# A change to a kernel

A Trainium2 kernel in Tile. Each change is traced through the code before it is run; then its result is given, and at the end why.

## The inputs

From the reference program:

~~~python
D_MODEL = 1024
BATCH = 1
SEQ = 512
DEPTH = 2
RET_HEADS = 4
RET_DK = 128
RET_DV = 128
FOX_HEADS = 8
FOX_DH = 64
D_FF = 2816
CHUNK = 128
Q_BLOCK = 128
ROPE_BASE = 10000.0
EPS = 1e-6
RET_QK = RET_HEADS * RET_DK
RET_V = RET_HEADS * RET_DV
FOX_W = FOX_HEADS * FOX_DH
IN_SPLITS = (RET_QK, RET_QK, RET_V, RET_V, FOX_W, FOX_W, FOX_W, FOX_HEADS, D_MODEL, D_MODEL)
IN_COLS = sum(IN_SPLITS)
BLOCK = 128
NORM_EPS = 1e-6
SWA_WINDOW = 128
SWA_HEADS = 4
SWA_KV_HEADS = 2
SWA_HEAD_DIM = 64
CONV_WIDTH = 256
CONV_K = 3
MLA_HEADS = 4
MLA_Q_RANK = 256
MLA_KV_RANK = 128
MLA_NOPE_DIM = 64
MLA_ROPE_DIM = 32
MLA_V_DIM = 64
ROPE_THETA = 10000.0
SB_HEADS = 4
SB_HEAD_DIM = 64
GROUP_WIDTH = 256
N_GROUPS = 4
D_MIX = GROUP_WIDTH * N_GROUPS
A_Q = SWA_HEADS * SWA_HEAD_DIM
A_KV = SWA_KV_HEADS * SWA_HEAD_DIM
SB_W = SB_HEADS * SB_HEAD_DIM
D_IN = int(sum(IN_SIZES))
SPLIT_IDX = [int(v) for v in np.cumsum(IN_SIZES)[:-1]]
_drawn_inputs = setup_inputs
def setup_inputs(seed=0):
    out = dict(first_inputs(seed))
    for name, value in second_inputs(seed + 1).items():
        if name != "x":
            out[name + "_2"] = value
    return out
def setup_inputs(seed=0):
    import zlib
    import numpy as np
    out = dict(_drawn_inputs(seed))
    spreads = {}
    factors = {'ret_norm': 3.362,
     'norm_ffn2': 2.733,
     'attn_sinks_2': 8.0,
     'conv_b_2': 8.0,
     'mla_q_norm_2': 5.922,
     'mla_kv_norm_2': 3.596}
    for name, (base, spread) in spreads.items():
        noise = np.random.default_rng([zlib.crc32(name.encode()), seed]).standard_normal(out[name].shape)
        drawn = base * np.exp(spread * noise) if base else spread * noise
        out[name] = __import__('jax').numpy.asarray(drawn.astype(out[name].dtype))
    for name, factor in factors.items():
        out[name] = (out[name] * factor).astype(out[name].dtype)
    return out
~~~

## The kernel

This version passes the check below. Parts that the changes do not touch are left out, as marked.

~~~python
from contextlib import ExitStack
import numpy as np
import concourse.bass as bass
import concourse.tile as tile
from concourse import mybir
from concourse._compat import with_exitstack
F32 = mybir.dt.float32
F32R = mybir.dt.float32r
I32 = mybir.dt.int32
AF = mybir.ActivationFunctionType
ALU = mybir.AluOpType
AX = mybir.AxisListType
PSUM = bass.MemoryType.PSUM
P = 128
S = 512
D = 1024
NK = 8
NF = 22
EPS = 1e-6
NEG = -1.0e30
SMALL = {}
# ... lines 22 to 44 left out
N_SMALL = _small_layout()
# ... lines 46 to 50 left out
def weave(main, fill, ratio):
    acc = 0.0
    for _ in main:
        acc += ratio
        while acc >= 1.0:
            acc -= 1.0
            if next(fill, None) is None:
                acc = -1e9
    drain(fill)
def drain(gen):
    for _ in gen:
        pass
def chain(*gens):
    for g in gens:
        yield from g
class Net:
    def __init__(self, ctx, tc, a):
# ... lines 68 to 70 left out
        self.cp = en(tc.tile_pool(name="const", bufs=1))
        self.xp = en(tc.tile_pool(name="xp", bufs=1))
        self.xgp = en(tc.tile_pool(name="xgp", bufs=16))
# ... lines 74 to 76 left out
        self.tp = en(tc.tile_pool(name="tp", bufs=6))
        self.rp = en(tc.tile_pool(name="rp", bufs=1))
        self.sp = en(tc.tile_pool(name="sp", bufs=2))
        self.ps = en(tc.tile_pool(name="ps", bufs=4, space=PSUM))
# ... lines 81 to 86 left out
        self.one = self.onesf[:, 0:1]
    def constants(self):
# ... lines 89 to 91 left out
        self.smul = cp.tile([P, P], F32, name="smul")
# ... lines 93 to 102 left out
    def t(self, name="t"):
        return self.tp.tile([P, S], F32, tag="t", name=name)
    PS_BUFS = {"mm": 3, "s": 2, "tp": 2, "pv": 1}
    def pst(self, tag, name="ps"):
        return self.ps.tile([P, S], F32, tag=tag, bufs=self.PS_BUFS[tag], name=name)
    def mmps(self):
        return self.pst("mm", "mmps")
    def col(self, name, i):
        o, _ = SMALL[name]
# ... lines 112 to 115 left out
    def weights(self, src, n=1024):
        nc = self.nc
        raw = self.wr.tile([P, WC], F32, tag="raw", name="wraw")
        nc.sync.dma_start(out=raw[:, :n], in_=src)
        m = n // 2
        halves = []
        for i in range(2):
            r = raw[:, i * m:i * m + m]
            hi = self.wh.tile([P, WC // 2], F32R, tag="hi", name="whi")[:, :m]
            nc.scalar.copy(hi, r)
            lo = self.wl.tile([P, WC // 2], F32R, tag="lo", name="wlo")[:, :m]
            nc.vector.tensor_tensor(out=lo, in0=r, in1=hi.bitcast(F32), op=ALU.subtract)
            halves.append((hi, lo))
        def get(c, w):
            hi, lo = halves[c // m]
            c %= m
            return hi[:, c:c + w], lo[:, c:c + w]
        return get
    def acc(self, out, items, start=True, stop=True):
        mm = self.nc.tensor.matmul
        n = len(items)
        for i, (lh, ll, rh, rl) in enumerate(items):
            mm(out, lhsT=lh, rhs=rh, start=start and i == 0, stop=False)
            mm(out, lhsT=lh, rhs=rl, start=False, stop=False)
            mm(out, lhsT=ll, rhs=rh, start=False, stop=stop and i == n - 1)
    def split(self, hi, lo, src):
        self.nc.scalar.copy(hi, src)
        self.nc.vector.tensor_tensor(out=lo, in0=src, in1=hi.bitcast(F32), op=ALU.subtract)
    def split_scaled(self, hi, lo, src, scale):
        self.nc.scalar.activation(hi, src, AF.Copy, scale=scale)
        self.nc.vector.scalar_tensor_tensor(out=lo, in0=src, scalar=scale, in1=hi.bitcast(F32),
                                            op0=ALU.mult, op1=ALU.subtract)
    def rsqrt(self, out, ms, n):
        nc = self.nc
        y = self.sp.tile([P, 16], F32, tag="ny", name="ny")[:, :n]
        b = self.sp.tile([P, 16], F32, tag="nb", name="nb")[:, :n]
        nc.vector.tensor_scalar(out=y.bitcast(I32), in0=ms.bitcast(I32), scalar1=-0.5, scalar2=1597463007.0,
                                op0=ALU.mult, op1=ALU.add)
        for it in range(3):
            nc.vector.tensor_tensor(out=b, in0=y, in1=y, op=ALU.mult)
            nc.vector.scalar_tensor_tensor(out=b, in0=b, scalar=-0.5, in1=ms, op0=ALU.mult, op1=ALU.mult)
            nc.vector.scalar_tensor_tensor(out=out if it == 2 else y, in0=b, scalar=1.5, in1=y,
                                           op0=ALU.add, op1=ALU.mult)
    def colsum(self, out, sq):
        for j in range(4):
            self.nc.tensor.matmul(out[:, j:j + 1], lhsT=sq[:, 128 * j:128 * j + 128], rhs=self.one,
                                  start=True, stop=True)
    def bcast(self, out_ps, r):
        for j in range(4):
            self.nc.tensor.transpose(out_ps[:, 128 * j:128 * j + 128], r[:, j:j + 1].to_broadcast([P, P]), self.identf)
    def smallcol(self, tag, n=4):
        return self.sp.tile([P, n], F32, tag=tag, name=tag)
    def norm_begin(self):
        self.xg = []
        self.sq = None
        self.sq2 = None
    def norm_tile(self, k, gain, second=None):
        hi = self.xgp.tile([P, S], F32R, tag="xg", name="xh")
        lo = self.xgp.tile([P, S], F32R, tag="xg", name="xl")
        self.split_scaled(hi, lo, self.x[k], gain)
        self.xg.append((hi, lo))
        self.sq = self.add_square(self.sq, self.x[k])
        if second is not None:
            self.sq2 = self.add_square(self.sq2, self.x[k], scale=second)
    def add_square(self, acc, src, scale=1.0):
        nc = self.nc
        if acc is None:
            acc = self.t("sqa")
            nc.scalar.activation(acc, src, AF.Square, scale=scale)
            return acc
        q = self.t("sq")
# ... lines 187 to 193 stand in the diff
        ms = self.smallcol("ms")
# ... lines 195 to 200 stand in the diff
        self.bcast(b, r)
        t = (pool or self.rp).tile([P, S], F32, tag=tag, name=tag)
        self.nc.scalar.copy(t, b)
        return t
    def norm_end(self):
        self.rs = self.rs_from(self.sq, D, "rs")
# ... lines 207 to 214 stand in the diff
    def ffn(self, w_in, w_out, next_gain, last=False, first=False):
# ... lines 216 to 229 stand in the diff
                        self.constants()
                    self.norm_end()
                    rsb = self.rsb
                t1 = self.t("t1")
                nc.vector.tensor_tensor(out=t1, in0=pa, in1=rsb, op=ALU.mult)
                nc.scalar.activation(t1, t1, AF.Silu)
                t2 = self.t("t2")
                nc.vector.tensor_tensor(out=t2, in0=pb, in1=rsb, op=ALU.mult)
                nc.vector.tensor_tensor(out=t2, in0=t1, in1=t2, op=ALU.mult)
                hi = up.tile([P, S], F32R, tag="u", bufs=2 * NF, name="uh")
# ... lines 240 to 247 left out
            for m in range(8):
                ps = self.mmps()
                for k in range(NF):
                    if n % 8 == 0:
                        wt = self.weights(w_out[n // 8])
                    self.acc(ps, [wt(128 * (n % 8), 128) + us[k]], start=k == 0, stop=k == NF - 1)
                    n += 1
                nc.vector.scalar_tensor_tensor(out=self.x[m], in0=ps, scalar=0.5, in1=self.x[m], op0=ALU.mult, op1=ALU.add)
                if last:
# ... lines 257 to 262 stand in the diff
        if bias is not None:
            nc.vector.tensor_tensor_reduce(out=t, in0=ps, in1=bias, scale=1.0, scalar=-3.0e38, op0=ALU.add, op1=ALU.max, accum_out=mx)
            src = t
        else:
            nc.vector.tensor_reduce(out=mx, in_=ps, axis=AX.X, op=ALU.max)
            src = ps
        sm = self.sp.tile([P, 1], F32, tag="sm", bufs=4, name="sm")
# ... lines 270 to 276 stand in the diff
        T = {}
        def place(e, i):
            key, o = ((("a", e), 0), (("m",), 256 * e), (("a", e), 128), (("b", e), 0))[i]
            if key not in T:
                T[key] = prob()
            return T[key][:, o:o + 128 * (i + 1)]
        def logits(i):
            n = 128 * (i + 1)
            sc = [self.pst("s", "sc")[:, :n] for _ in range(2)]
            ops = []
# ... lines 287 to 296 left out
        def bank(kb, half, pv):
            qs = [i for i in (2 * half, 2 * half + 1) if i >= kb]
            w = 128 * len(qs)
            tp = self.pst("tp", "ptp")[:, :2 * w]
# ... lines 301 to 306 left out
            vh, vl = v_of(kb)
            o3 = pv.rearrange("p (e c) -> p e c", e=2)[:, :, 256 - w:]
            h3, l3 = (v.rearrange("p (e c) -> p e c", e=2) for v in (hi, lo))
            self.acc(o3, [(vh, vl, h3, l3)], start=kb == 0, stop=kb == 2 * half + 1)
        for half in range(2):
# ... lines 312 to 314 left out
            pv = self.pst("pv", "pv")
# ... lines 316 to 319 left out
    def mix(self, l, next_gain):
        nc, a = self.nc, self.a
        xg = self.xg
        w = a["mix_w"][l]
        C = {"rq": 0, "rk": 4, "rg": 8, "fq": 12, "fk": 16, "gr": 20, "gf": 28}
        with self.tc.tile_pool(name="mix", bufs=1) as mp:
            BUFS = {"A": 10, "c": 2, "v": 8, "qk": 10, "pt": 8, "raw": 8, "gt": 4}
# ... lines 327 to 346 left out
            rs, rsb = self.rs, self.rsb
# ... lines 348 to 373 left out
            cs = mt("A", F32, "cosr")
# ... lines 375 to 461 left out
            yt = {}
            def fox_attn(p):
                bias = []
# ... lines 465 to 486 left out
            def gate(nm, m, tile_of):
                ps = self.proj(w[C[nm] + m], xg)
                g = tile_of()
                nc.vector.tensor_tensor(out=g, in0=ps, in1=rsb, op=ALU.mult)
                nc.scalar.activation(g, g, AF.Tanh, scale=0.5)
                gates[nm, m] = g
                yield 1
            drain(ret_proj(0))
            drain(ret_proj(1))
            weave(chain(*(ret_attn(h) for h in range(2))), chain(ret_proj(2), ret_proj(3)), 0.4)
            weave(chain(*(ret_attn(h) for h in range(2, 4))), chain(ret_gate(0), ret_gate(1)), 0.3)
            drain(chain(ret_gate(2), ret_gate(3)))
            drain(chain(fv_proj(0), fv_proj(1), ret_norm(), fox_proj(0), fox_proj(1)))
# ... lines 500 to 503 left out
            drain(gate("gf", 0, lambda: self.t("g")))
            for i in range(8):
                src = raw[i] if i < 4 else yt[i - 4]
# ... lines 507 to 510 left out
            for m in range(8):
                for nm in ("gr", "gf"):
                    if (nm, m) not in gates:
                        drain(gate(nm, m, lambda: self.t("g")))
                th = [gates["gr", m], gates["gf", m]]
                wo = self.weights(a["mix_o"][l][m])
                pr = self.mmps()
# ... lines 518 to 532 left out
    def reduce_angle(self, ang, shape_of):
        nc = self.nc
        k, kh = shape_of(F32, "k"), shape_of(F32R, "kh")
        khf = kh.bitcast(F32)
        two_pi = 2.0 * np.pi
        c1 = round(two_pi * 2 ** 9) / 2 ** 9
        c2 = round((two_pi - c1) * 2 ** 21) / 2 ** 21
        c3 = two_pi - c1 - c2
        for _ in range(2):
            nc.vector.tensor_scalar(out=k, in0=ang, scalar1=1.0 / two_pi, scalar2=12582912.0, op0=ALU.mult, op1=ALU.add)
            nc.vector.tensor_scalar(out=k, in0=k, scalar1=12582912.0, scalar2=None, op0=ALU.subtract)
            nc.vector.tensor_copy(kh, k)
            nc.vector.tensor_tensor(out=k, in0=k, in1=khf, op=ALU.subtract)
            for c in (c1, c2, c3):
                for v in (khf, k):
                    nc.vector.scalar_tensor_tensor(out=ang, in0=v, scalar=-float(c), in1=ang, op0=ALU.mult, op1=ALU.add)
        lim = 3.1415925
        nc.vector.tensor_scalar(out=ang, in0=ang, scalar1=lim, scalar2=-lim, op0=ALU.min, op1=ALU.max)
    def trig(self, cos, sin, ang):
        nc = self.nc
        nc.scalar.activation(cos, ang, AF.Abs)
        nc.vector.tensor_scalar(out=cos, in0=cos, scalar1=-1.0, scalar2=float(np.pi / 2), op0=ALU.mult, op1=ALU.add)
        nc.scalar.activation(cos, cos, AF.Sin)
# ... lines 556 to 577 stand in the diff
        self.sink = hp.tile([P, 4, 16], F32, name="sink")
        nc.vector.tensor_tensor(out=self.sink, in0=pf.unsqueeze(2).to_broadcast([P, 4, 16]),
                                in1=frq[:, 0:16].unsqueeze(1).to_broadcast([P, 4, 16]), op=ALU.mult)
        self.reduce_angle(self.sink, lambda dt, n: hp.tile([P, 4, 16], dt, name=n))
        self.trig(self.cosk, self.sink, self.sink)
    def hybrid(self, l, hp, rbp, out):
        nc, a = self.nc, self.a
        xg = self.xg
        w = a["hyb_w"][l]
        ident = self.r["ident"]
        mm = nc.tensor.matmul
        C = {"cq": 0, "ckv": 2, "aq": 3, "ak": 5, "dq": 6, "dk": 8, "bb": 10, "bc": 12, "bx": 14, "gate": 16}
        BUFS = {"qk": 14, "v": 10, "y": 8, "pt": 6, "pr": 8}
        def ht(tag, dt=F32R, name=None):
            return hp.tile([P, S], dt, tag=tag, bufs=BUFS[tag], name=name or tag)
        def latent(i0, n, gains):
            res, sq = [], None
            for i in range(n):
                ps = self.proj(w[i0 + i], xg)
                hi, lo = ht("qk"), ht("qk")
                self.split_scaled(hi, lo, ps, self.col(gains, i))
                res.append((hi, lo))
                sq = self.add_square(sq, ps)
            return res, sq
        cq, sqq = latent(C["cq"], 2, f"nq{l}")
        if l == 0:
            rs0 = self.rs_from(self.sq, D, "rs0")
            cs = self.pst("tp", "cs1")
# ... lines 606 to 613 left out
            rsb = self.bc_sbuf(rs)
        else:
            self.norm_end()
            rs, rsb = self.rs, self.rsb
# ... lines 618 to 628 left out
        dv = [(ht("v"), ht("v")) for _ in range(2)]
        kr = self.t("kr")[:, :128].rearrange("p (j c) -> p j c", j=4)
        for tt in range(4):
            sl = slice(128 * tt, 128 * tt + 128)
            self.split_scaled(avh[:, sl], avl[:, sl], kvb[tt][:, 0:128], rs[:, tt:tt + 1])
            c = slice(256 * (tt % 2), 256 * (tt % 2) + 256)
            self.split_scaled(dv[tt // 2][0][:, c], dv[tt // 2][1][:, c], kvb[tt][:, 128:384], rs[:, tt:tt + 1])
# ... lines 636 to 638 left out
        k1, k2 = kr[:, :, 0:16], kr[:, :, 16:32]
        for o, u, v, op in ((ko[:, :, 0:16], k1, k2, ALU.subtract), (ko[:, :, 16:32], k2, k1, ALU.add)):
            nc.vector.tensor_tensor(out=kt, in0=v, in1=self.sink, op=ALU.mult)
            nc.vector.tensor_tensor(out=o, in0=u, in1=self.cosk, op=ALU.mult)
            nc.vector.tensor_tensor(out=o, in0=o, in1=kt, op=op)
# ... lines 644 to 650 stand in the diff
        r2 = self.smallcol("r2")
        nc.vector.tensor_tensor(out=r2, in0=rs, in1=rs, op=ALU.mult)
        ms = self.smallcol("ms8", 8)
        for i, width in enumerate((256, 128)):
            nc.vector.scalar_tensor_tensor(out=ms[:, 4 * i:4 * i + 4], in0=cs[:, 4 * i:4 * i + 4], scalar=1.0 / width, in1=r2,
                                           op0=ALU.mult, op1=ALU.mult)
        nc.vector.tensor_scalar(out=ms, in0=ms, scalar1=EPS, scalar2=None, op0=ALU.add)
        rl = self.smallcol("rl", 8)
        self.rsqrt(rl, ms, 8)
        for i in range(2):
            nc.vector.tensor_tensor(out=rl[:, 4 * i:4 * i + 4], in0=rl[:, 4 * i:4 * i + 4], in1=rs, op=ALU.mult)
        rqb = self.bc_sbuf(rl[:, 0:4], "rsb2", rbp)
# ... lines 663 to 669 stand in the diff
            nc.vector.tensor_tensor(out=g, in0=ps, in1=rsb, op=ALU.mult)
            th = self.t("th")
            tanhs.append(nc.scalar.activation(th, g, AF.Tanh, scale=0.5))
# ... lines 673 to 689 stand in the diff
            if scale == 1.0:
                nc.vector.tensor_tensor(out=t, in0=ps, in1=rsb, op=ALU.mult)
            else:
                nc.vector.scalar_tensor_tensor(out=t, in0=ps, scalar=scale, in1=rsb, op0=ALU.mult, op1=ALU.mult)
            hi, lo = ht("qk"), ht("qk")
            self.split(hi, lo, t)
            return hi, lo
        aq = [scaled(w[C["aq"] + j], 1.0) for j in range(2)]
        akh, akl = scaled(w[C["ak"]], 1.0)
        sk = self.cols(f"snk{l}")
        sk8 = self.smallcol("sk8")
        nc.vector.tensor_scalar(out=sk8, in0=sk, scalar1=8.0, scalar2=None, op0=ALU.mult)
        def swa():
            ya = hp.tile([P, 2, S], F32, tag="ya", bufs=1, name="ya")
            for i in range(4):
                n = 256 if i else 128
                qs = slice(128 * i, 128 * i + 128)
                ks = slice(128 * (i + 1) - n, 128 * (i + 1))
                prs = []
                for g in range(2):
                    bs = slice(64 * g, 64 * g + 64)
                    sc = self.pst("s", "asc")
                    for j in range(2):
                        mm(sc[:, 256 * j:256 * j + n], lhsT=ident, rhs=self.r["swa"][:, 256 - n:256], start=j == 0, stop=False)
                    for j in range(2):
                        self.acc(sc[:, 256 * j:256 * j + n], [(aq[j][0][bs, qs], aq[j][1][bs, qs], akh[bs, ks], akl[bs, ks])],
# ... lines 716 to 718 left out
                    sm = self.sp.tile([P, 2], F32, tag="asm", bufs=4, name="asm")
                    es = self.sp.tile([P, 2], F32, tag="aes", bufs=4, name="aes")
                    nc.vector.tensor_reduce(out=mx, in_=sc3, axis=AX.X, op=ALU.max)
                    nc.vector.tensor_tensor(out=mx, in0=mx, in1=sk8[:, 2 * g:2 * g + 2], op=ALU.max)
                    nc.vector.tensor_scalar(out=mx, in0=mx, scalar1=-0.125, scalar2=None, op0=ALU.mult)
                    pr = ht("pr", F32)
                    for j in range(2):
                        nc.scalar.activation(pr[:, 256 * j:256 * j + n], sc[:, 256 * j:256 * j + n], AF.Exp, bias=mx[:, j:j + 1],
                                             scale=0.125, accum_out=sm[:, j:j + 1])
                    nc.vector.tensor_tensor(out=es, in0=mx, in1=sk[:, 2 * g:2 * g + 2], op=ALU.add)
                    nc.scalar.activation(es, es, AF.Exp)
# ... lines 730 to 737 stand in the diff
                for c in range(n // 128):
                    tp = self.pst("tp", "atp")
                    for h in range(4):
                        o = 256 * (h % 2) + 128 * c
                        nc.tensor.transpose(tp[:, 128 * h:128 * h + 128], prs[h // 2][:, o:o + 128], self.identf)
                    hi, lo = ht("pt"), ht("pt")
                    self.split(hi, lo, tp)
                    kb = i + 1 - n // 128 + c
                    ks = slice(128 * kb, 128 * kb + 128)
                    self.acc(pv, [(avh[:, ks], avl[:, ks], hi, lo)], start=c == 0, stop=c == n // 128 - 1)
                    yield 1
                for g in range(2):
                    bs = slice(64 * g, 64 * g + 64)
                    nc.scalar.copy(ya[bs, :, qs], pv[bs, 256 * g:256 * g + 256].rearrange("p (j c) -> p j c", j=2))
            group(0, [ya[:, 0], ya[:, 1]])
        mla = {}
        def mla_values():
            mla["uq"] = self.weights(a["hyb_uq"][l], 768)
            wkv = self.weights(a["hyb_ukv"][l], 512)
            mv = [(ht("v"), ht("v")) for _ in range(2)]
            for half in range(2):
                ps = self.mmps()
                for e in range(2):
                    sl = slice(256 * half + 128 * e, 256 * half + 128 * e + 128)
                    self.acc(ps[:, 256 * e:256 * e + 256], [(ckv[0][0][:, sl], ckv[0][1][:, sl]) + wkv(256, 256)])
                for e in range(2):
                    c = slice(256 * e, 256 * e + 256)
                    tt = 2 * half + e
                    self.split_scaled(mv[half][0][:, c], mv[half][1][:, c], ps[:, c], rl[:, 4 + tt:5 + tt])
            mla["v"] = mv
            for p in range(2):
                kps = self.mmps()
                self.acc(kps, [wkv(128 * p, 128) + ckv[0]])
# ... lines 771 to 800 stand in the diff
            def evac(half, pv):
                for e in range(2):
                    nc.scalar.copy(yt[rows(e), 256 * half:256 * half + 256], pv[rows(e), 256 * e:256 * e + 256])
            def v_of(kb):
                c = 256 * (kb % 2) + 128 * p
                hi, lo = mla["v"][kb // 2]
                return hi[:, c:c + 128], lo[:, c:c + 128]
            yield from self.causal_pair(
                lambda e, q: tuple(v[0:96, q] for v in mla["q", 2 * p + e]),
                lambda e, n: tuple(v[0:96, :n] for v in mla["k", 2 * p + e]),
                v_of, 96.0 ** -0.5, None, lambda: ht("pr", F32), lambda: ht("pt"), evac)
        dqk = {}
        def stick_proj(p):
            dqk["q", p] = scaled(w[C["dq"] + p], 0.125)
            yield 1
            dqk["k", p] = scaled(w[C["dk"] + p], 1.0)
# ... lines 817 to 877 stand in the diff
            u = self.t("cu")
            nc.vector.tensor_tensor(out=u, in0=ps, in1=rsb, op=ALU.mult)
            nc.vector.tensor_tensor(out=u, in0=u, in1=rsb, op=ALU.mult)
            yield 1
# ... lines 882 to 888 stand in the diff
            yield 1
            ps = self.proj(w[C["bb"] + i], xg)
            nc.vector.tensor_tensor(out=u, in0=ps, in1=rsb, op=ALU.mult)
# ... lines 892 to 930 stand in the diff
            os_.append(o)
        pb = self.bc_sbuf(self.rs_from(sq, D, "rsp"))
        if l == 0:
            self.norm_begin()
        for k in range(NK):
# ... lines 936 to 947 left out
def tile_kernel(ctx: ExitStack, tc: tile.TileContext, a: dict, out: bass.AP):
# ... lines 949 to 953 left out
    with tc.tile_pool(name="hyb", bufs=1) as hp, tc.tile_pool(name="rbp", bufs=2) as rbp:
# ... lines 955 to 969 left out
def _rope_table():
    half = 64
    inv = np.power(10000.0, -np.arange(0, 128, 2).astype(np.float64) / 128).astype(np.float32)
    ang = (np.arange(S, dtype=np.float32)[None, :] * inv[:, None]).astype(np.float64)
# ... lines 974 to 996 left out
def _layout(inp):
# ... lines 998 to 1022 left out
    sm = np.zeros((P, N_SMALL), np.float32)
# ... lines 1024 to 1035 left out
    order = np.concatenate([np.arange(64) + 64 * h for h in (0, 2, 1, 3)])
    full = np.concatenate([order, np.arange(256, 1024)])
    for l in range(2):
# ... lines 1039 to 1043 left out
        put(f"cw{l}", colsof(f["conv_w_2"][l].reshape(-1)))
        put(f"cb{l}", colsof(f["conv_b_2"][l]))
        put(f"snk{l}", f["attn_sinks_2"][l][None, :])
    w = f["w_in_2"]
    names = ("aq", "ak", "av", "bb", "bc", "bx", "cq", "ckv", "kr", "dq", "dk", "dv", "gate")
    o = np.cumsum([0, 256, 128, 128, 256, 256, 256, 256, 128, 32, 256, 256, 256, 1024])
    part = {n: w[:, :, o[i]:o[i + 1]] for i, n in enumerate(names)}
    part["aq"] = part["aq"][:, :, order]
    part["gate"] = part["gate"][:, :, full]
# ... lines 1053 to 1064 stand in the diff
    frq[:, 0:16] = fr
    frq[:, 16] = np.tile(fr, 8)
    frq[:, 17] = np.tile(np.repeat([-1.0, 1.0], 16), 4)
    a["frq"] = frq
    a["small"] = sm
    a["cst"] = _consts()
    return a
_OUT = ((NK, P, S), "float32")
# ... lines 1073 to 1087 left out
~~~

## The check

Each version is built for the chip and then run in the instruction-level simulator with its race detector on. The run must end, and the outputs must be finite and agree with the reference within bounds. A version can fail by a data race, a semaphore race, a deadlock, NaN or inf, wrong values, a read of memory that it has not written, or a refusal by the build. The simulator fills memory that was never written with NaN and refuses most reads of bytes that still belong to an earlier tile. Tile gives a tile its slot at its first write; tiles of one tag take their slots in the order in which the code first writes them, while other ready work may be reordered; a deadlock over slots is found when the kernel is built.

## Change 1, to the kernel above

~~~diff
--- before.py
+++ after.py
@@ -187,7 +187,7 @@
         nc.scalar.activation(q, src, AF.Square, scale=scale)
         nc.gpsimd.tensor_tensor(out=acc, in0=acc, in1=q, op=ALU.add)
         return acc
-    def rs_from(self, sq, width, tag):
+    def rs_from(self, sq, width, tag, times=None):
         nc = self.nc
         cs = self.pst("tp", "cs")
         self.colsum(cs, sq)
@@ -195,6 +195,8 @@
         nc.vector.tensor_scalar(out=ms, in0=cs[:, 0:4], scalar1=1.0 / width, scalar2=EPS, op0=ALU.mult, op1=ALU.add)
         r = self.smallcol(tag)
         self.rsqrt(r, ms, 4)
+        if times is not None:
+            nc.vector.tensor_scalar(out=r, in0=r, scalar1=times, scalar2=None, op0=ALU.mult)
         return r
     def bc_sbuf(self, r, tag="rsb", pool=None):
         b = self.pst("pv", "bc")
@@ -207,8 +209,8 @@
         self.rsb = self.bc_sbuf(self.rs)
     def items(self, w, xs, base=0):
         return [w(base + 128 * k, 128) + xs[k] for k in range(len(xs))]
-    def proj(self, src, xs=None):
-        w = self.weights(src)
+    def proj(self, src, xs=None, w=None):
+        w = w or self.weights(src)
         ps = self.mmps()
         self.acc(ps, self.items(w, xs or self.xg))
         return ps
@@ -216,14 +218,18 @@
         nc = self.nc
         with self.tc.tile_pool(name="ffn", bufs=1) as up:
             us = []
+            w0 = None
             if first:
                 self.norm_begin()
                 for k in range(NK):
                     nc.sync.dma_start(out=self.x[k], in_=self.a["xT"][k])
+                    if k == 0:
+                        w0 = self.weights(w_in[0])
+                for k in range(NK):
                     self.norm_tile(k, self.col("nf10", k))
             xg = self.xg
             for i in range(NF):
-                pa = self.proj(w_in[2 * i], xg)
+                pa = self.proj(w_in[2 * i], xg, w0 if i == 0 else None)
                 pb = self.proj(w_in[2 * i + 1], xg)
                 if i == 0:
                     if first:
@@ -257,6 +263,11 @@
                     self.norm_tile(m, self.gfp[:, m:m + 1], self.col("nfin", m))
                 else:
                     self.norm_tile(m, next_gain(m))
+    def scale_rows(self, t, r, on_act):
+        if on_act:
+            self.nc.scalar.activation(t, t, AF.Copy, scale=r)
+        else:
+            self.nc.vector.tensor_scalar(out=t, in0=t, scalar1=r, scalar2=None, op0=ALU.mult)
     def softmax(self, ps, t, scale, bias=None):
         nc = self.nc
         mx = self.sp.tile([P, 1], F32, tag="mx", bufs=4, name="mx")
@@ -270,7 +281,7 @@
         nc.vector.tensor_scalar(out=mx, in0=mx, scalar1=-scale, scalar2=None, op0=ALU.mult)
         nc.scalar.activation(t, src, AF.Exp, bias=mx, scale=scale, accum_out=sm)
         nc.vector.reciprocal(out=sm, in_=sm)
-        nc.vector.tensor_scalar(out=t, in0=t, scalar1=sm, scalar2=None, op0=ALU.mult)
+        self.scale_rows(t, sm, bias is None)
     def causal_pair(self, q_of, k_of, v_of, scale, bias, prob, ptile, evac):
         nc = self.nc
         mm = nc.tensor.matmul
@@ -556,22 +567,20 @@
         nc.scalar.activation(sin, ang, AF.Sin)
     def rope_tables(self, hp):
         nc, a = self.nc, self.a
-        R = slice(64, 96)
         frq = hp.tile([P, 18], F32, name="frq")
-        nc.scalar.dma_start(out=frq, in_=a["frq"])
+        nc.sync.dma_start(out=frq, in_=a["frq"])
         pi = self.t("pi")
-        nc.scalar.dma_start(out=pi[R].bitcast(I32), in_=a["posb"])
-        cq = hp.tile([P, S], F32, name="cosq")
-        self.cosq, self.krf = cq[R], cq[0:32]
-        self.sinq = hp.tile([P, S], F32, name="sinq")[R]
+        nc.sync.dma_start(out=pi.bitcast(I32), in_=a["posb"])
+        self.cosq = hp.tile([P, S], F32, name="cosq")
+        self.sinq = hp.tile([P, S], F32, name="sinq")
         ang = self.sinq
-        nc.vector.tensor_copy(ang, pi[R].bitcast(I32))
-        nc.vector.tensor_scalar(out=ang, in0=ang, scalar1=frq[R, 16:17], scalar2=None, op0=ALU.mult)
-        self.reduce_angle(ang, lambda dt, n: self.tp.tile([P, S], dt, tag="t", name=n)[R])
+        nc.vector.tensor_copy(ang, pi.bitcast(I32))
+        nc.vector.tensor_scalar(out=ang, in0=ang, scalar1=frq[:, 16:17], scalar2=None, op0=ALU.mult)
+        self.reduce_angle(ang, lambda dt, n: self.tp.tile([P, S], dt, tag="t", name=n))
         self.trig(self.cosq, self.sinq, ang)
-        nc.vector.tensor_scalar(out=self.sinq, in0=self.sinq, scalar1=frq[R, 17:18], scalar2=None, op0=ALU.mult)
+        nc.vector.tensor_scalar(out=self.sinq, in0=self.sinq, scalar1=frq[:, 17:18], scalar2=None, op0=ALU.mult)
         pc = hp.tile([P, 4], I32, name="pc")
-        nc.scalar.dma_start(out=pc, in_=a["posc"])
+        nc.sync.dma_start(out=pc, in_=a["posc"])
         pf = hp.tile([P, 4], F32, name="pf")
         nc.vector.tensor_copy(pf, pc)
         self.cosk = hp.tile([P, 4, 16], F32, name="cosk")
@@ -644,7 +653,8 @@
         krp = self.pst("tp", "krp")
         for tt in range(4):
             nc.tensor.transpose(krp[0:32, 128 * tt:128 * tt + 128], ko[:, tt], self.identf)
-        nc.scalar.copy(self.krf, krp[0:32])
+        krf = self.t("krf")
+        nc.scalar.copy(krf[0:32], krp[0:32])
         cs = self.pst("tp", "cs2")
         self.colsum(cs[:, 0:4], sqq)
         self.colsum(cs[:, 4:8], sqkv)
@@ -663,7 +673,6 @@
         rkvb = self.bc_sbuf(rl[:, 4:8], "rsb2", rbp)
         y = [None] * 8
         tanhs = []
-        gms = self.smallcol("gms", 16)
         def gate(i):
             ps = self.proj(w[C["gate"] + i], xg)
             g = self.t("g")
@@ -673,17 +682,24 @@
             y[i] = ht("y", F32)
             nc.vector.scalar_tensor_tensor(out=y[i], in0=th, scalar=1.0, in1=g, op0=ALU.add, op1=ALU.mult)
             yield 1
+        zs = {}
         def group(gi, ts):
             sq = None
-            for i, t in enumerate(ts):
+            for t in ts:
                 sq = self.add_square(sq, t)
-            cs = self.pst("tp", "gcs")
-            self.colsum(cs, sq)
-            nc.vector.tensor_scalar(out=gms[:, 4 * gi:4 * gi + 4], in0=cs[:, 0:4], scalar1=1.0 / 256, scalar2=EPS,
-                                    op0=ALU.mult, op1=ALU.add)
             for i, t in enumerate(ts):
                 i += 2 * gi
                 nc.vector.scalar_tensor_tensor(out=y[i], in0=t, scalar=self.col(f"ngrp{l}", i), in1=y[i], op0=ALU.mult, op1=ALU.mult)
+            r = self.rs_from(sq, 256, "gr", 0.5)
+            b = self.pst("tp", "gbc")
+            self.bcast(b, r)
+            for i in (2 * gi, 2 * gi + 1):
+                nc.vector.tensor_tensor(out=y[i], in0=y[i], in1=b, op=ALU.mult)
+        def operand(gi):
+            for i in (2 * gi, 2 * gi + 1):
+                hi, lo = [self.xgp.tile([P, S], F32R, tag="xg", name="zh") for _ in range(2)]
+                self.split(hi, lo, y[i])
+                zs[i] = (hi, lo)
         def scaled(src, scale):
             ps = self.proj(src, xg)
             t = self.t("pq")
@@ -730,8 +746,7 @@
                     nc.vector.tensor_tensor(out=sm, in0=sm, in1=es, op=ALU.add)
                     nc.vector.reciprocal(out=sm, in_=sm)
                     for j in range(2):
-                        nc.vector.tensor_scalar(out=pr[:, 256 * j:256 * j + n], in0=pr[:, 256 * j:256 * j + n],
-                                                scalar1=sm[:, j:j + 1], scalar2=None, op0=ALU.mult)
+                        self.scale_rows(pr[:, 256 * j:256 * j + n], sm[:, j:j + 1], True)
                     prs.append(pr)
                     yield 1
                 pv = self.pst("pv", "apv")
@@ -771,30 +786,38 @@
                 for e in range(2):
                     t = self.t("mk")
                     nc.vector.tensor_tensor(out=t[0:64], in0=kps[64 * e:64 * e + 64], in1=rkvb[64 * e:64 * e + 64], op=ALU.mult)
-                    nc.gpsimd.tensor_copy(t[64:96], self.krf)
+                    nc.gpsimd.tensor_copy(t[64:96], krf[0:32])
                     kh, kl = ht("qk"), ht("qk")
                     self.split(kh[0:96], kl[0:96], t[0:96])
                     mla["k", 2 * p + e] = kh, kl
             yield 1
-        R = slice(64, 96)
         swap = list(range(16, 32)) + list(range(16))
-        def mla_query(h):
+        def mla_rope():
             ps = self.mmps()
-            self.acc(ps[0:96], [mla["uq"](384 * k + 96 * h, 96) + cq[k] for k in range(2)])
-            t = self.t("mq")
-            nc.vector.tensor_tensor(out=t[0:96], in0=ps[0:96], in1=rqb[0:96], op=ALU.mult)
-            sw = self.t("msw")
-            nc.vector.stream_shuffle(out=sw[R], in_=t[R], mask=swap)
-            nc.vector.tensor_tensor(out=sw[R], in0=sw[R], in1=self.sinq, op=ALU.mult)
-            nc.vector.tensor_tensor(out=t[R], in0=t[R], in1=self.cosq, op=ALU.mult)
-            nc.vector.tensor_tensor(out=t[R], in0=t[R], in1=sw[R], op=ALU.add)
-            qh, ql = ht("qk"), ht("qk")
-            self.split(qh[0:96], ql[0:96], t[0:96])
-            mla["q", h] = qh, ql
+            self.acc(ps, [mla["uq"](384 * k + 256, 128) + cq[k] for k in range(2)])
+            t, sw = self.t("mr"), self.t("msw")
+            nc.vector.tensor_tensor(out=t, in0=ps, in1=rqb, op=ALU.mult)
+            nc.vector.stream_shuffle(out=sw, in_=t, mask=swap)
+            nc.vector.tensor_tensor(out=sw, in0=sw, in1=self.sinq, op=ALU.mult)
+            nc.vector.tensor_tensor(out=t, in0=t, in1=self.cosq, op=ALU.mult)
+            nc.vector.tensor_tensor(out=t, in0=t, in1=sw, op=ALU.add)
+            mla["r"] = t
+            yield 1
+        def mla_query(p):
+            ps = self.mmps()
+            self.acc(ps, [mla["uq"](384 * k + 128 * p, 128) + cq[k] for k in range(2)])
+            for e in range(2):
+                h = 2 * p + e
+                t = self.t("mq")
+                nc.vector.tensor_tensor(out=t[0:64], in0=ps[64 * e:64 * e + 64], in1=rqb[64 * e:64 * e + 64], op=ALU.mult)
+                nc.scalar.copy(t[64:96], mla["r"][32 * h:32 * h + 32])
+                qh, ql = ht("qk"), ht("qk")
+                self.split(qh[0:96], ql[0:96], t[0:96])
+                mla["q", h] = qh, ql
             yield 1
         yc = []
         def mla_attn(p):
-            yt = self.t("yc")
+            yt = ht("v", F32, "yc")
             yc.append(yt)
             def rows(e):
                 return slice(64 * e, 64 * e + 64)
@@ -817,61 +840,84 @@
             yield 1
         yd = []
         def stick(p):
-            yt = self.t("yd")
+            yt = ht("v", F32, "yd")
             yd.append(yt)
-            nl, pvs = [{}, {}], []
-            place = []
-            for e in range(2):
-                A, B, Cc = [(ht(t), ht(t)) for t in (("pr",) * 3, ("qk",) * 3)[e]]
-                place.append({3: (A, 0), 2: (A, 128), 1: (B, 0), 0: (Cc, 0)})
-                pvs.append(None)
             (qh, ql), (kh, kl) = dqk["q", p], dqk["k", p]
-            for kb in (3, 2, 1, 0):
-                n = 512 - 128 * kb
-                ks = slice(128 * kb, 128 * kb + 128)
-                zs = []
+            nl, zs, pvs = {}, {}, {}
+            def both(t, w):
+                return t.rearrange("p (e c) -> p e c", e=2)[:, :, 256 - w:]
+            def first(half, kb):
+                q0 = max(2 * half, kb)
+                w = 128 * (2 * half + 2 - q0)
+                qs, ks = slice(128 * q0, 128 * q0 + w), slice(128 * kb, 128 * kb + 128)
+                z = self.pst(("s", "tp")[half], "dz")
+                zs[half, kb] = z
+                z3 = both(z, w)
+                ops = []
                 for e in range(2):
                     bs = slice(64 * e, 64 * e + 64)
-                    z = self.pst(("s", "tp")[kb % 2], "dz")[:, :n]
-                    zs.append(z)
-                    self.acc(z, [(kh[bs, ks], kl[bs, ks], qh[bs, 128 * kb:], ql[bs, 128 * kb:])])
-                    t = self.t("lk")[:, :n]
-                    nc.scalar.activation(t, z, AF.Abs)
-                    nc.scalar.activation(t, t, AF.Exp, scale=-1.0)
-                    nc.scalar.activation(t, t, AF.Ln, bias=self.one)
-                    nc.vector.scalar_tensor_tensor(out=t, in0=z, scalar=0.0, in1=t, op0=ALU.max, op1=ALU.add)
-                    nc.vector.tensor_tensor(out=t[:, 0:128], in0=t[:, 0:128], in1=self.smul, op=ALU.mult)
-                    (th, tl), o = place[e][kb]
-                    hi, lo = th[:, o:o + n], tl[:, o:o + n]
-                    self.split(hi, lo, t)
-                    nl[e][kb] = (hi, lo)
+                    ops.append([(kh[bs, ks], qh[bs, qs]), (kh[bs, ks], ql[bs, qs]), (kl[bs, ks], qh[bs, qs])])
+                for e in range(2):
+                    for i, (lh, r) in enumerate(ops[e]):
+                        mm(z3[:, e], lhsT=lh, rhs=r, start=e == 0 and i == 0, stop=e == 1 and i == 2)
+                t = self.t("lk")
+                t3 = both(t, w)
+                nc.scalar.activation(t3, z3, AF.Abs)
+                table(nc.scalar.activation(t3, t3, AF.Exp, scale=-1.0))
+                table(nc.scalar.activation(t3, t3, AF.Ln, bias=self.one))
+                nc.vector.scalar_tensor_tensor(out=t3, in0=z3, scalar=0.0, in1=t3, op0=ALU.max, op1=ALU.add)
+                if kb >= 2 * half:
+                    d3 = t3[:, :, 0:128]
+                    nc.vector.tensor_tensor(out=d3, in0=d3, in1=self.smul.unsqueeze(1).to_broadcast([P, 2, P]), op=ALU.mult)
+                hi, lo = ht("pr"), ht("pr")
+                self.split(both(hi, w), both(lo, w), t3)
+                nl[half, kb] = hi, lo
+            def second(half, kb):
+                q0 = max(2 * half, kb)
+                w = 128 * (2 * half + 2 - q0)
+                z = zs[half, kb]
+                z3 = both(z, w)
+                for v in nl[half, kb]:
+                    mm(z3, lhsT=self.r["tri"], rhs=both(v, w), start=False, stop=False, skip_group_check=True)
+                for k2 in range(kb + 1, 2 * half + 2):
+                    w2 = 128 * (2 * half + 2 - max(2 * half, k2))
+                    for v in nl[half, k2]:
+                        mm(both(z, w2), lhsT=self.r["negones"], rhs=both(v, w2), start=False, stop=False, skip_group_check=True)
+                if kb >= 2 * half:
+                    mm(z3[:, :, 0:128], lhsT=ident, rhs=self.r["sadd"].unsqueeze(1).to_broadcast([P, 2, P]), start=False, stop=True,
+                       skip_group_check=True)
+                t = self.t("sa")
+                t3 = both(t, w)
+                table(nc.scalar.activation(t3, z3, AF.Exp))
+                hi, lo = ht("pt"), ht("pt")
+                h3, l3 = both(hi, w), both(lo, w)
+                self.split(h3, l3, t3)
+                c = 256 * (kb % 2) + 128 * p
+                vh, vl = dv[kb // 2][0][:, c:c + 128], dv[kb // 2][1][:, c:c + 128]
+                top = kb == 2 * half + 1
+                if top:
+                    pvs[half] = self.pst("pv", "dpv")
+                pv = pvs[half]
+                p3 = both(pv, w)
+                if kb == 2 * half:
+                    mm(p3[:, :, 0:128], lhsT=vh, rhs=h3[:, :, 0:128], start=False, stop=False)
+                    mm(p3[:, :, 128:], lhsT=vh, rhs=h3[:, :, 128:], start=False, stop=False)
+                else:
+                    mm(p3, lhsT=vh, rhs=h3, start=top, stop=False)
+                mm(p3, lhsT=vh, rhs=l3, start=False, stop=False)
+                mm(p3, lhsT=vl, rhs=h3, start=False, stop=kb == 0)
+                if kb == 0:
+                    for e in range(2):
+                        bs = slice(64 * e, 64 * e + 64)
+                        nc.scalar.copy(yt[bs, 256 * half:256 * half + 256], pv[bs, 256 * e:256 * e + 256])
+            units = ((0, 1), (1, 3), (0, 0), (1, 2), (1, 1), (1, 0))
+            for n in range(len(units) + 1):
+                if n < len(units):
+                    first(*units[n])
                     yield 1
-                for e in range(2):
-                    z = zs[e]
-                    for v in nl[e][kb]:
-                        mm(z, lhsT=self.r["tri"], rhs=v, start=False, stop=False, skip_group_check=True)
-                    for k2 in range(kb + 1, 4):
-                        for v in nl[e][k2]:
-                            mm(z[:, 128 * (k2 - kb):], lhsT=self.r["negones"], rhs=v, start=False, stop=False, skip_group_check=True)
-                    mm(z[:, 0:128], lhsT=ident, rhs=self.r["sadd"], start=False, stop=True, skip_group_check=True)
-                    t = self.t("sa")[:, :n]
-                    nc.scalar.activation(t, z, AF.Exp)
-                    hi, lo = ht("pt")[:, :n], ht("pt")[:, :n]
-                    self.split(hi, lo, t)
-                    c = 256 * (kb % 2) + 128 * p
-                    vh, vl = dv[kb // 2][0][:, c:c + 128], dv[kb // 2][1][:, c:c + 128]
-                    if kb == 3:
-                        pvs[e] = self.pst(("pv", "mm")[e], "dpv")
-                    pv = pvs[e]
-                    mm(pv[:, 128 * kb:128 * kb + 128], lhsT=vh, rhs=hi[:, 0:128], start=kb == 3, stop=False)
-                    if kb < 3:
-                        mm(pv[:, 128 * kb + 128:], lhsT=vh, rhs=hi[:, 128:], start=False, stop=False)
-                    mm(pv[:, 128 * kb:], lhsT=vh, rhs=lo, start=False, stop=False)
-                    mm(pv[:, 128 * kb:], lhsT=vl, rhs=hi, start=False, stop=kb == 0)
+                if n:
+                    second(*units[n - 1])
                     yield 1
-            for e in range(2):
-                bs = slice(64 * e, 64 * e + 64)
-                nc.scalar.copy(yt[bs], pvs[e][bs])
         yb = []
         def conv(i):
             ps = self.proj(w[C["bc"] + i], xg)
@@ -882,7 +928,7 @@
             ps = self.proj(w[C["bx"] + i], xg)
             nc.vector.tensor_tensor(out=u, in0=ps, in1=u, op=ALU.mult)
             cw = [self.col(f"cw{l}", 2 * j + i) for j in range(3)]
-            t = self.t("yb")
+            t = ht("v", F32, "yb")
             nc.vector.tensor_scalar(out=t, in0=u, scalar1=cw[2], scalar2=None, op0=ALU.mult)
             nc.vector.scalar_tensor_tensor(out=t[:, 1:], in0=u[:, :511], scalar=cw[1], in1=t[:, 1:], op0=ALU.mult, op1=ALU.add)
             nc.vector.scalar_tensor_tensor(out=t[:, 2:], in0=u[:, :510], scalar=cw[0], in1=t[:, 2:], op0=ALU.mult, op1=ALU.add)
@@ -892,39 +938,40 @@
             nc.vector.scalar_tensor_tensor(out=t, in0=t, scalar=self.col(f"cb{l}", i), in1=u, op0=ALU.add, op1=ALU.mult)
             yb.append(t)
             yield 1
+        pre = []
+        def set_table():
+            with ExitStack() as st:
+                for i in tanhs:
+                    st.enter_context(self.tc.issue_after(i.ins))
+                pre.append(nc.scalar.preload_act_table_set("natural_log_exp_and_others"))
+            yield 1
+        def table(i):
+            self.tc.add_manual_dep(i.ins, pre[0].ins.name, mybir.DependencyInfo(mybir.DependencyClass.NoSync, mybir.DependencyReason.DATA),
+                                   reason="table set")
         drain(chain(gate(0), gate(1)))
-        weave(swa(), chain(mla_values(), *(mla_query(h) for h in range(4)), gate(4), gate(5)), 0.5)
-        weave(chain(mla_attn(0), mla_attn(1)), chain(stick_proj(0), gate(6), gate(7), gate(2), gate(3)), 0.3)
+        weave(swa(), chain(mla_values(), mla_rope(), mla_query(0), mla_query(1), gate(4), gate(5), gate(6), gate(7), gate(2), gate(3)), 0.6)
+        drain(set_table())
+        weave(mla_attn(0), chain(stick_proj(0), conv(0)), 0.3)
+        weave(mla_attn(1), chain(stick_proj(1)), 0.2)
         group(2, yc)
-        drain(stick_proj(1))
-        with ExitStack() as st:
-            for i in tanhs:
-                st.enter_context(self.tc.issue_after(i.ins))
-            pre = nc.scalar.preload_act_table_set("natural_log_exp_and_others")
-        with self.tc.issue_after(pre.ins):
-            weave(chain(stick(0), stick(1)), chain(conv(0), conv(1)), 0.25)
+        weave(chain(stick(0), stick(1)), conv(1), 0.15)
+        operand(0)
+        operand(2)
         group(1, yb)
+        operand(1)
         group(3, yd)
+        operand(3)
         if l == 0:
             rs0b = self.bc_sbuf(rs0, "rsb2", rbp)
             for k in range(NK):
                 nc.vector.scalar_tensor_tensor(out=self.x[k], in0=self.x[k], scalar=self.col("nfin", k), in1=rs0b,
                                                op0=ALU.mult, op1=ALU.mult)
-        gr = self.smallcol("gr", 16)
-        self.rsqrt(gr, gms, 16)
-        nc.vector.tensor_scalar(out=gr, in0=gr, scalar1=0.5, scalar2=None, op0=ALU.mult)
-        zs = []
-        for gi in range(4):
-            b = self.pst("s", "gbc")
-            self.bcast(b, gr[:, 4 * gi:4 * gi + 4])
-            for i in (2 * gi, 2 * gi + 1):
-                nc.vector.tensor_tensor(out=y[i], in0=y[i], in1=b, op=ALU.mult)
-                hi, lo = [self.xgp.tile([P, S], F32R, tag="xg", name="zh") for _ in range(2)]
-                self.split(hi, lo, y[i])
-                zs.append((hi, lo))
+        order = (0, 1, 4, 5, 2, 3, 6, 7)
         os_, sq = [], None
         for m in range(8):
-            ps = self.proj(a["hyb_out"][l][m], zs)
+            wt = self.weights(a["hyb_out"][l][m])
+            ps = self.mmps()
+            self.acc(ps, [wt(128 * k, 128) + zs[k] for k in order])
             o = ht("qk", F32, "o")
             nc.scalar.copy(o, ps)
             sq = self.add_square(sq, o)
@@ -1053,12 +1100,14 @@
     a["hyb_w"] = np.concatenate([_pack(part[n]) for n in ("cq", "ckv", "aq", "ak", "dq", "dk", "bb", "bc", "bx", "gate")], axis=1)
     kvd = np.concatenate([part["av"], part["dv"], part["kr"]], axis=2)
     a["hyb_kvd"] = kvd.reshape(2, 4, 2, P, 416).transpose(0, 1, 3, 2, 4).reshape(2, 4, P, 832)
-    a["hyb_uq"] = f["mla_w_uq_2"].reshape(2, 2, P, 384).transpose(0, 2, 1, 3).reshape(2, P, 768)
+    uq = f["mla_w_uq_2"].reshape(2, 2, P, 4, 96)
+    uq = np.concatenate([uq[..., :64].reshape(2, 2, P, 256), uq[..., 64:].reshape(2, 2, P, 128)], axis=-1)
+    a["hyb_uq"] = uq.transpose(0, 2, 1, 3).reshape(2, P, 768)
     kv = f["mla_w_ukv_2"].reshape(2, P, 4, 2, 64)
     a["hyb_ukv"] = kv.transpose(0, 1, 3, 2, 4).reshape(2, P, 512)
     a["hyb_out"] = _pack(f["w_out_2"][:, full])
     pos = f["positions_2"].reshape(S)
-    a["posb"] = np.broadcast_to(pos, (32, S))
+    a["posb"] = np.broadcast_to(pos, (P, S))
     a["posc"] = pos.reshape(4, P).T
     fr = np.power(10000.0, -np.arange(16).astype(np.float64) / 16).astype(np.float32)
     frq = np.zeros((P, 18), np.float32)
~~~

### Trace

1. Hunks in order.
- `rs_from` gains `times`; `proj` gains `w`.
- `ffn`: `w0 = self.weights(w_in[0])` after the load of `x[0]`; tags raw, hi, lo.
- `scale_rows`: in-place ScalarE Copy with pointer `scale`, in `swa` and, where `bias` is None, in `softmax`.
- `rope_tables`: all 128 partitions, DMAs on `nc.sync`, `posb` is (P, S).
- `krf` becomes a tile of tag "t" (`bufs=6`).
- `group` normalises at once: tags "gr" (4 columns), "ms", PSUM "tp"; `operand` writes tag "xg" (`bufs=16`).
- `mla_rope`, `mla_query(p)`, `hyb_uq` repacked; `mla["r"]` is tag "t".
- `yc`, `yd`, `yb` move to tag "v" (10).
- `stick`: both heads in one bank; tags "s", "tp", "pv", "pr", "pt".
- `set_table`, `table`, new weave order, output projection by `order`.

2. `w0`. One `weights` call takes one raw, two hi, two lo, and `pa` at `i == 0` reads them before the next call. All eight x loads are traced before any `norm_tile`. Closed by `w = w or self.weights(src)`.

3. Rope and `uq`. `frq[:, 16] = np.tile(fr, 8)` and `np.tile(np.repeat([-1, 1], 16), 4)` cover 128 partitions with period 32. Per k the 384 columns are 256 nope (head-major) then 128 rope. `uq(384k + 256, 128)` gives c = 256 and 640; with m = 384, 640 % 384 = 256, ending at 384. `128 * p` gives heads 2p and 2p+1. `mla["r"][32h:32h+32]` starts at 0, 32, 64, 96, a single-input copy to `t[64:96]`. In `mla_query` the SBUF input `rqb[64e:]` is the only SBUF input beside PSUM. Values agree.

4. Tag "t", can `krf` and `mla["r"]` hold slots too long? In `swa` no `self.t` occurs until `group(0)` at its end. Writes after `krf`: gate 0 and 1 (g, th, released after y), four "mk" reading `krf`, which then frees. Then mr, msw, four "mq"; mr frees after the fourth. Sources of `sqq`, `sqkv` free at `colsum`. The weights of uq and wkv hold four hi until `mla_query(1)`; those queries need no further `weights` call, and the pool size is left out.

5. Tag "qk" (14). cq 4, ckv 2, aq 4, ak 2 = 12. `mla_values` writes 8 k tiles; ckv frees after the second `kps`. Order in the old code was the same with queries reading cq: k 8 and q 8 arrive while aq and ak free as `swa` ends. cq now frees after the matmuls of `mla_query(1)`. Those come after `mla_query(0)` needs 4 tiles only in "mq" and "mm" holdings: mm has 3, with kps p0, kps p1 and `mla_rope` taking the third. The `swa` logits use "s", so aq and ak free independently; `swa` needs "pr", "pt", "tp", "pv" only. After `swa`: cq 4 + k 8 = 12, two free; matmuls of both queries fit in "mm", cq frees, total 16 wanted against 14. The last two tiles belong to head 3. `mla_attn(0)` reads heads 0, 1 and frees 8. Head 3 holds one "mm" bank, mr and one "mq" meanwhile. Gates follow in "mm" order with two banks, use g and th: live "t" is 4. `mla_attn(0)` does not need them blocked. The old code also wrote 16 tiles before `mla_attn`; the count resolves by release from pair 0.

6. Tag "v" (10). av 2, dv 4, mv 4 = 10. av frees after `swa`: yc0, then yb0 take those. yc1 is first written in `mla_attn(1)`, half 0, with mv still needed for half 1. Live then: dv 4, mv 4, yc0, yb0 = 10. yc1 is the eleventh. Is the first count right? `avh, avl` are allocated in lines left out; `avh[:, sl]` spans 512 columns beside `dv = ht("v")`, and 2 + 4 + 4 equals the constant 10. If av used another tag, the live set at yc1 is unchanged: dv 4 + mv 4 + yc0 + yb0.

7. Is yb0 written before yc1? `weave(mla_attn(0), chain(stick_proj(0), conv(0)), 0.3)` ends in `drain(fill)`, so `t = ht("v", F32, "yb")` and its first write `tensor_scalar(out=t, in0=u ...)` precede all of `mla_attn(1)`. yc0 is written by `evac` in `mla_attn(0)`. Both precede yc1.

8. Who can free a slot for yc1?
- yc0 is read by `group(2, yc)`. Its reads are `add_square(sq, yc0)` and the `scalar_tensor_tensor` into `y[4]`. Neither reads yc1. `y[4]` was written by gate 4. Since ready work may be reordered, these two can run before `mla_attn(1)` ends, subject to tag order: `add_square` first-writes "sqa" of tag "t". Earlier "t" writes in code must come first: `stick_proj(1)`'s "pq" twice, and any in `causal_pair`; `softmax` writes into `prob()` ("pr").
- `stick_proj(1)` "pq" tiles free only after `split` into "qk": 4 tiles. After pair 0 frees 8: pair 1 holds 8, dqk0 4, leaving 2. dq1 splits; dk1 waits holding one "pq" written. "sqa" can then be written: live "t" is pq, sqa, with conv(0)'s "cu" freed. Under six.
- So yc0 is released without yc1, and yc1 takes its slot. The suspected deadlock depends on the scheduler hoisting; the stated rule permits it. Step 6's shortage closes.

9. Later "v": mv frees after `mla_attn(1)`; yd0, yb1, yd1 with dv 4, yb0: 8 or 9. Fits. `operand(0)` writes "xg" after conv(1), the last reader of `xg`, is drained.

10. `stick.first`, the matmuls. `z3[:, e]` for e = 0 and 1 lie in one tile `z`, [P, 512] fp32, one bank. e = 0 uses `kh[0:64]`, `qh[0:64]`; e = 1 uses `[64:128]`. The Trainium skill, "TensorE: Matmul & The Clock Gate", states that the row tile follows the operands' start partition and that distinct row groups run concurrently. So these are two row tiles, both writing partitions 0 to 127.

11. Ordering between them. The last e = 0 matmul `(kl, qh)` is followed directly by the first e = 1 matmul, with `start` false. Columns are disjoint (first unit (0, 1): w = 128, columns 128:256 and 384:512), so no data dependency joins them; they have queue order only. The Trainium skill, "PSUM — Partial Sum Buffer", states that different row tiles may not access one bank at once, that software must synchronise them, and that such writes raise the collision. Tile gives two TensorE writes queue order only. The old code gave each e its own tile: `z = self.pst(...)` inside `for e`; `logits` does likewise with `sc = [... for _ in range(2)]`. That separation is removed, and no wait replaces it. This is a bank conflict on every unit.

12. Accumulation bits. `start` only on the first matmul clears the bank; e = 1 columns overwrite, then add. `pv`: `top` starts; new columns at `kb == 2*half` overwrite. For half 1, kb 3, 2, 1, 0 arrive in that order. "pr": half 1 holds 8 at (1, 0), half 0 freed after `second(0, 0)`. "pv" has 1 slot: `second(1, 3)` precedes `second(0, 0)` in code and waits for half 0's evacuation; z tiles "tp" (1,3), (1,2) fill 2, `second(0, 0)` uses "s" and "pt" 4 of 6. It can be hoisted.

13. Weighing. Slot shortages in steps 5, 8 and 12 close only by reordering, so a build deadlock stays possible and would come first. The row-tile conflict of step 11 occurs on every schedule at the first `first(0, 1)`. Forecast: a PSUM bank conflict.

Verdict before the run: it fails with a data race (chance of passing: 14 in 100).

### Result

The version failed with a data race.

~~~text
PsumBankConflict: PSUM bank conflict (core 0): PE WRITE(dz_20352) and the earlier PE WRITE(dz_20352) both use PSUM bank 6, partitions 0-31, and nothing orders them: the earlier instruction is PE instruction #11432 and engine PE is only synchronized with PE instructions through #11416. PSUM collision: two Tensor Engine matmuls from different row tiles (stationary operands at SBUF partitions 0 and 64, tiling mode 64x128) write the same PSUM bank quadrant (partitions 0-127 and 0-127) without ordering. The PE array runs different row tiles of one tiling mode concurrently; on trn2 this is NRT error 1004 (PSUM_COLLISION) at 4 or more fp32 columns per matmul and silently wrong sums at 1-2 columns.
Prior Instruction I-20355 :  PE Matmult out=[dt.float32@dz_20352_set+128:[[512, 128], [1, 128]]] in=[dt.float32r@qk_19797_set+128:[[512, 64], [1, 128]], dt.float32r@qk_19904_set+128:[[512, 64], [1, 128]]] start_tensor_calc=False stop_tensor_calc=False tile_size=(64, 128) tile_position=(0, 0) 
Current Instruction I-20356 :  PE Matmult out=[dt.float32@dz_20352_set+384:[[512, 128], [1, 128]]] in=[dt.float32r@qk_19797_set+32896:[[512, 64], [1, 128]], dt.float32r@qk_19903_set+32896:[[512, 64], [1, 128]]] start_tensor_calc=False stop_tensor_calc=False tile_size=(64, 128) tile_position=(64, 0) 
Current Instruction Traceback:
  File 
~~~

## Trying a fix

Steps 10 and 11 found it. I-20355 is the last e = 0 matmul of `first`, tile_position (0, 0), columns from 128; I-20356 is the first e = 1 matmul, position (64, 0), columns from 384. Both write bank 6 of dz_20352, #11432 still unsynchronized behind #11416.

~~~diff
--- before.py
+++ after.py
@@ -858,10 +858,10 @@
                     bs = slice(64 * e, 64 * e + 64)
                     ops.append([(kh[bs, ks], qh[bs, qs]), (kh[bs, ks], ql[bs, qs]), (kl[bs, ks], qh[bs, qs])])
+                t = self.t("lk")
+                t3 = both(t, w)
                 for e in range(2):
                     for i, (lh, r) in enumerate(ops[e]):
-                        mm(z3[:, e], lhsT=lh, rhs=r, start=e == 0 and i == 0, stop=e == 1 and i == 2)
-                t = self.t("lk")
-                t3 = both(t, w)
-                nc.scalar.activation(t3, z3, AF.Abs)
+                        mm(z3[:, e], lhsT=lh, rhs=r, start=e == 0 and i == 0, stop=i == 2, skip_group_check=e == 1)
+                    nc.scalar.activation(t3[:, e], z3[:, e], AF.Abs)
                 table(nc.scalar.activation(t3, t3, AF.Exp, scale=-1.0))
                 table(nc.scalar.activation(t3, t3, AF.Ln, bias=self.one))
~~~

The ScalarE `Abs` of head 0 waits for its three matmuls, and Tile serializes ScalarE and TensorE on one bank, so head 1's first matmul waits for that read. Only the first matmul clears bits, so head 1 overwrites its clear columns and later sums still add. No tile is added. Remaining risks are a bank dependency that ignores disjoint columns, the group check around the early stop, and a later fault that this one hid; these seem smaller than the case for passing. Chance of passing: 80 in 100.

The patched version passed the check.

The run confirms that the ordering suffices and that the values agree; the patched version was not run on a chip. The patch cures the fault: ScalarE's read of head 0 now stands between the row tiles. It orders more than needed, since head 1 waits for that `Abs` and not just for head 0's matmuls, and `Abs` is split in two. Contracting over 128 partitions with the other head's rows zeroed is another place to mend.

## Why change 1 failed

The rule is that of the Trainium skill, "PSUM — Partial Sum Buffer": different row tiles may not write one bank at once, and software must synchronise them, disjoint columns or not. Before the change, `z = self.pst(...)` inside `for e` gave each head its own bank; `swa` takes one tile per `g`, whose two `j` share a row tile.

A run on the chip would fail too: the message gives error 1004 at 4 or more columns per matmul, and these write 128 (not run).

The trace in hindsight. The forecast before the first run was right; steps 10 and 11 decided it.

False: step 4, "Writes after `krf`: gate 0 and 1": three "pq" tiles from `scaled` (two `aq`, one `ak`) come first. Also step 4, "The weights of uq and wkv hold four hi until `mla_query(1)`": `wkv` is last read by the second `kps` in `mla_values`, so only the two hi of uq stay that long. Step 5, "`swa` needs "pr", "pt", "tp", "pv" only": beside the "s" named just before, it also takes "ya", small columns of `sp` and, through `group(0, ...)`, "t". Also step 5, "Head 3 holds one "mm" bank, mr and one "mq" meanwhile": only its "mq" tile waits, since the multiply that reads `ps` and the copy that reads `mla["r"]` need no "qk" slot; so the gates that follow are not left "with two banks" by it either.

The failing version built and ran as far as `stick`, and the patched version ran to its end, so the slot doubts of steps 5, 8 and 12 did not become a deadlock. No second fault lay behind the first. Steps 4 (weight pool size, part of `swa`), 6 (tag of `avh`) and 8 (`causal_pair`) rested on left-out lines.

To carry over. When a change merges the outputs of several heads into one PSUM tile, read the start partition of each matmul's operands: two row tiles of one tiling mode writing the same quadrant of one bank with nothing that orders them beyond the queue can collide, even at disjoint columns. For row tiles of one tiling mode it is cured when each row tile has its own PSUM tile, or the contraction runs as a single tile, or a real wait or an explicit drain, such as a wait on another engine's read of the first output, stands between them.
